# A change to a kernel

A Trainium2 kernel in Tile. Each change is traced through the code before it is run; then its result is given, and at the end why.

## The inputs

From the reference program:

~~~python
D_MODEL = 1024
BATCH = 1
SEQ = 1024
DEPTH = 1
RWKV_WIDTH = D_MODEL // 2
RWKV_HEAD = 64
RWKV_HEADS = RWKV_WIDTH // RWKV_HEAD
DECAY_LORA = 64
AAA_LORA = 64
GATE_LORA = 128
LNX_EPS = 64e-5
DECAY_SCALE = math.exp(-0.5)
SSM_WIDTH = D_MODEL // 2
SSM_GROUP = 16
SSM_GROUPS = SSM_WIDTH // SSM_GROUP
SSM_STATE = 64
D_FF = 4 * D_MODEL
NORM_EPS = 1e-6
SHIFT_COLS = 3 * RWKV_WIDTH + DECAY_LORA + AAA_LORA + GATE_LORA
IN_COLS = SHIFT_COLS + SSM_WIDTH + 2 * D_MODEL
kernel_name = "rwkv7_s5_gated_hybrid"
_first_inputs = setup_inputs
_narrow_inputs = setup_inputs
~~~

The reference program's inputs, by name, type and shape:

~~~text
x: float32 [1, 1024, 1024]
norm1_g: float32 [1, 1024]
w_in: float32 [1, 1024, 4352]
mu_shift: float32 [1, 1792]
k_k: float32 [1, 512]
k_a: float32 [1, 512]
r_k: float32 [1, 8, 64]
w0: float32 [1, 512]
w_decay_up: float32 [1, 64, 512]
a0: float32 [1, 512]
w_aaa_up: float32 [1, 64, 512]
w_gate_up: float32 [1, 128, 512]
lnx_w: float32 [1, 512]
lnx_b: float32 [1, 512]
w_rwkv_proj: float32 [1, 512, 1024]
a_re: float32 [1, 32, 64]
a_im: float32 [1, 32, 64]
log_dt: float32 [1, 32]
b_re: float32 [1, 32, 64, 16]
b_im: float32 [1, 32, 64, 16]
c_re: float32 [1, 32, 16, 64]
c_im: float32 [1, 32, 16, 64]
d_skip: float32 [1, 512]
w_glu: float32 [1, 512, 2048]
b_glu: float32 [1, 2048]
w_out: float32 [1, 1024, 1024]
norm2_g: float32 [1, 1024]
w_ff_up: float32 [1, 1024, 4096]
w_ff_down: float32 [1, 4096, 1024]
norm_f_g: float32 [1024]
~~~

## The kernel

This version passes the check below.

~~~python
import math
from contextlib import ExitStack
import numpy as np
import concourse.bass as bass
import concourse.tile as tile
from concourse import mybir
from concourse._compat import with_exitstack
F32 = mybir.dt.float32
F32R = mybir.dt.float32r
I32 = mybir.dt.int32
AF = mybir.ActivationFunctionType
ALU = mybir.AluOpType
PSUM = bass.MemoryType.PSUM
DRAM = bass.MemoryType.DRAM
DEC = math.exp(-0.5)
MAGIC = 12582912.0
CST = {}
_o = 0
for _n, _w in (("ident", 128), ("bones", 128), ("cmat", 128), ("mAL", 128), ("mLO", 128),
               ("mG2", 64), ("mscan", 520), ("bones2", 2), ("ones", 1), ("mhalf", 8)):
    CST[_n] = (_o, _w)
    _o += _w
NCST = _o
COL = {}
_o = 0
for _n, _w in (("g1", 8), ("mu", 14), ("kk", 4), ("ka", 4), ("rk", 4), ("w0", 4), ("a0", 4),
               ("lnw", 4), ("lnb", 4), ("bglu", 16), ("g2", 8), ("gf", 8)):
    COL[_n] = (_o, _w)
    _o += _w
NCOL = _o
def shape_consts():
    c = np.zeros((128, NCST), np.float32)
    def put(n, a):
        o, w = CST[n]
        c[:, o:o + w] = a
    p = np.arange(128)
    h, t = (p // 64)[:, None], (p % 64)[:, None]
    s, i = (p // 64)[None], (p % 64)[None]
    put("ident", np.eye(128))
    put("bones", h == s)
    put("cmat", np.eye(128) - (h == s) / 64.0)
    put("mAL", (h != s) & (i < t))
    put("mLO", np.where((h == s) & (i < t), np.where(t // 32 == i // 32, -1.0, 1.0), 0.0))
    put("mG2", t <= np.arange(64)[None])
    m = np.ones(520)
    m[::65] = 0
    put("mscan", m[None])
    put("bones2", h == np.arange(2)[None])
    put("ones", 1.0)
    put("mhalf", -0.5)
    return c
def two_pi_parts():
    x = 2 * math.pi
    parts = []
    for _ in range(4):
        e = math.floor(math.log2(abs(x)))
        q = 2.0 ** (e - 9)
        v = math.floor(x / q) * q
        parts.append(v)
        x -= v
    return parts
@with_exitstack
def trunk(ctx, tc, A):
    nc = tc.nc
    PE, V, S, G, SY = nc.tensor, nc.vector, nc.scalar, nc.gpsimd, nc.sync
    def pool(name, bufs=1, space=None, c=None):
        kw = {} if space is None else {"space": space}
        return (c or ctx).enter_context(tc.tile_pool(name=name, bufs=bufs, **kw))
    cp = pool("const")
    wp = pool("wt", 2)
    dr = pool("scratch", 1, DRAM)
    ps_mm = pool("ps_mm", 4, PSUM)
    cst = cp.tile([128, NCST], F32, name="cst")
    SY.dma_start(out=cst, in_=A["cst"])
    col = cp.tile([128, NCOL], F32, name="col")
    SY.dma_start(out=col, in_=A["cols"])
    def K(n):
        o, w = CST[n]
        return cst[:, o:o + w]
    def P(n, i):
        o, w = COL[n]
        return col[:, o + i:o + i + 1]
    def PS(n):
        o, w = COL[n]
        return col[:, o:o + w]
    ident = K("ident")
    def ts(e, out, in0, s1, op0, s2=None, op1=None):
        if op1 is None:
            e.tensor_scalar(out=out, in0=in0, scalar1=s1, scalar2=None, op0=op0)
        else:
            e.tensor_scalar(out=out, in0=in0, scalar1=s1, scalar2=s2, op0=op0, op1=op1)
    def tt(out, a, b, op):
        V.tensor_tensor(out=out, in0=a, in1=b, op=op)
    def stt(out, a, s, b, op0, op1):
        V.scalar_tensor_tensor(out=out, in0=a, scalar=s, in1=b, op0=op0, op1=op1)
    def act(out, in_, f, **kw):
        S.activation(out=out, in_=in_, func=f, **kw)
    M_, A_, B_ = ALU.mult, ALU.add, ALU.subtract
    omu = cp.tile([128, 14], F32, name="omu")
    ts(V, omu, PS("mu"), -1.0, M_, 1.0, A_)
    hw0 = cp.tile([128, 4], F32, name="hw0")
    ts(V, hw0, PS("w0"), 0.5, M_)
    ha0 = cp.tile([128, 4], F32, name="ha0")
    ts(V, ha0, PS("a0"), 0.5, M_)
    hka = cp.tile([128, 4], F32, name="hka")
    ts(V, hka, PS("ka"), 0.5, M_)
    ohka = cp.tile([128, 4], F32, name="ohka")
    ts(V, ohka, PS("ka"), -0.5, M_, 1.0, A_)
    hbg = cp.tile([128, 8], F32, name="hbg")
    ts(V, hbg, col[:, COL["bglu"][0] + 8:COL["bglu"][0] + 16], 0.5, M_)
    rs = [cp.tile([128, 512], F32, name=f"rs{h}") for h in range(2)]
    def load_w(src, n):
        raw = wp.tile([128, n], F32, tag="wraw", name="wraw")
        SY.dma_start(out=raw, in_=src)
        hi = wp.tile([128, n], F32R, tag="whi", name="whi")
        act(hi, raw, AF.Copy)
        lo = wp.tile([128, n], F32R, tag="wlo", name="wlo")
        tt(lo, raw, hi.bitcast(F32), B_)
        return hi, lo
    def mmacc(out, w, nk, rhi, rlo, k0=0):
        hi, lo = w
        for k in range(nk):
            a = slice((k0 + k) * 128, (k0 + k) * 128 + 128)
            PE.matmul(out, lhsT=hi[:, a], rhs=rhi(k), start=(k == 0), stop=False)
            PE.matmul(out, lhsT=hi[:, a], rhs=rlo(k), start=False, stop=False)
            PE.matmul(out, lhsT=lo[:, a], rhs=rhi(k), start=False, stop=(k == nk - 1))
    def mmtile(p, tag="mm"):
        return p.tile([128, 512], F32, tag=tag, name=tag)
    def bcast_tok(get, src, n, psd):
        dup = get().rearrange("p (a b c) -> p a b c", a=4, b=n)
        V.tensor_copy(out=dup, in_=src.unsqueeze(3).to_broadcast([128, 4, n, 128 // n]))
        for j in range(4):
            PE.matmul(psd[:, j * 128:j * 128 + 128], lhsT=dup[:, j].rearrange("p a b -> p (a b)"),
                      rhs=ident, start=True, stop=True)
    def token_stat(pool_, psum_pool, tag, sq, rhs, n, scale, shift, op1):
        p = psum_pool.tile([128, 4, n], F32, tag=tag, name="stat")
        for j in range(4):
            PE.matmul(p[:, j, :], lhsT=sq[:, j * 128:j * 128 + 128], rhs=rhs, start=True, stop=True)
        m = pool_.tile([128, 4, n], F32, tag=f"stat{n}", name="statm")
        ts(V, m, p, scale, M_, shift, op1)
        G.tensor_tensor(out=m, in0=m, in1=K("mhalf")[:, 0:4 * n].rearrange("p (a b) -> p a b", b=n),
                        op=ALU.pow)
        return m
    uD = [dr.tile([128, 8, 128], F32, name=f"uD{i}") for i in range(4)]
    sD = [dr.tile([128, 8, 128], F32, name=f"sD{i}") for i in range(4)]
    yD = [dr.tile([128, 1024], F32, name=f"yD{i}") for i in range(4)]
    zD = {(n, i, h): dr.tile([128, 512], F32, name=f"zD{n}{i}{h}")
          for n in ("rm", "km", "vm") for i in range(4) for h in range(2)}
    eD = [[dr.tile([128, 512], F32, name=f"eD{i}{j}") for i in range(4)] for j in range(2)]
    ybD = [dr.tile([128, 1024], F32, name=f"ybD{i}") for i in range(8)]
    win = ctx.enter_context(ExitStack())
    wc_ = pool("wconst", 1, None, win)
    are_a = wc_.tile([128, 3, 16], F32, name="sa")
    SY.dma_start(out=are_a, in_=A["sa"])
    sct = wc_.tile([128, 2, 256], F32, name="sct")
    SY.dma_start(out=sct, in_=A["sc"])
    dskt = wc_.tile([16, 2, 16], F32, name="dskt")
    SY.dma_start(out=dskt, in_=A["dsk"])
    lora = wc_.tile([128, 512], F32, name="lora")
    SY.dma_start(out=lora, in_=A["lora"])
    wgate = wc_.tile([128, 512], F32, name="wgate")
    SY.dma_start(out=wgate, in_=A["wgate"])
    pwr = wc_.tile([128, 16, 9], F32, name="pwr")
    pwi = wc_.tile([128, 16, 9], F32, name="pwi")
    bbr = wc_.tile([128, 16, 16], F32, name="bbr")
    bbi = wc_.tile([128, 16, 16], F32, name="bbi")
    nci = wc_.tile([128, 16, 16], F32, name="nci")
    mag8 = wc_.tile([128, 16], F32, name="mag8")
    ce1 = wc_.tile([128, 16], F32, name="ce1")
    se1 = wc_.tile([128, 16], F32, name="se1")
    with tc.tile_pool(name="s5prep", bufs=1) as sp:
        cnt = [0]
        sbt = sp.tile([128, 2, 256], F32, name="sbt")
        SY.dma_start(out=sbt, in_=A["sb"])
        def nt(shape=(128, 16), dt=F32):
            cnt[0] += 1
            return sp.tile(list(shape), dt, name=f"sp{cnt[0]}")
        def exp_acc(out, x):
            n, r, q = nt(), nt(), nt()
            ts(V, n, x, 1.4426950408889634, M_, MAGIC, A_)
            ts(V, n, n, -MAGIC, A_)
            hi = 0.693359375
            lo = math.log(2.0) - hi
            stt(r, n, -hi, x, M_, A_)
            stt(r, n, -lo, r, M_, A_)
            ts(V, q, r, 1.0 / 5040, M_)
            for d in (720, 120, 24, 6, 2, 1):
                stt(q, q, 1.0 / d, r, A_, M_)
            ts(V, q, q, 1.0, A_)
            ts(V, n, n, -127.0, ALU.max, 127.0, ALU.min)
            b = nt(dt=I32)
            ts(V, b, n, 127.0, A_, 8388608.0, M_)
            tt(out, q, b.bitcast(F32), M_)
        tp = two_pi_parts()
        def sincos(sn, cs, x):
            m, r, v = nt(), nt(), nt()
            ts(V, m, x, 1.0 / (2 * math.pi), M_, MAGIC, A_)
            ts(V, m, m, -MAGIC, A_)
            stt(r, m, -tp[0], x, M_, A_)
            for q in tp[1:]:
                stt(r, m, -q, r, M_, A_)
            ts(V, r, r, 3.1415925, ALU.min, -3.1415925, ALU.max)
            act(sn, r, AF.Sin)
            ts(V, v, r, -1.0, M_)
            tt(v, v, r, ALU.min)
            ts(V, v, v, math.pi / 2, A_)
            act(cs, v, AF.Sin)
        are, aim, dt, x1, th, mag, sn, cs = [nt() for _ in range(8)]
        exp_acc(dt, are_a[:, 2, :])
        ts(V, are, are_a[:, 0, :], -1e-4, ALU.min)
        V.tensor_copy(out=aim, in_=are_a[:, 1, :])
        tt(x1, dt, are, M_)
        exp_acc(mag, x1)
        tt(th, dt, aim, M_)
        sincos(sn, cs, th)
        th8 = nt()
        ts(V, th8, th, 8.0, M_)
        sincos(se1, ce1, th8)
        tt(mag8, mag, mag, M_)
        tt(mag8, mag8, mag8, M_)
        tt(mag8, mag8, mag8, M_)
        V.memset(pwr[:, :, 0:1], 1.0)
        V.memset(pwi[:, :, 0:1], 0.0)
        abr, abi = pwr[:, :, 1], pwi[:, :, 1]
        tt(abr, mag, cs, M_)
        tt(abi, mag, sn, M_)
        t1, t2 = nt(), nt()
        for k in range(2, 9):
            tt(t1, abr, pwr[:, :, k - 1], M_)
            tt(t2, abi, pwi[:, :, k - 1], M_)
            tt(pwr[:, :, k], t1, t2, B_)
            tt(t1, abr, pwi[:, :, k - 1], M_)
            tt(t2, abi, pwr[:, :, k - 1], M_)
            tt(pwi[:, :, k], t1, t2, A_)
        den, nr, cr, ci = nt(), nt(), nt(), nt()
        tt(t1, are, are, M_)
        tt(t2, aim, aim, M_)
        tt(den, t1, t2, A_)
        V.reciprocal(out=den, in_=den)
        ts(V, nr, abr, -1.0, A_)
        tt(t1, nr, are, M_)
        tt(t2, abi, aim, M_)
        tt(cr, t1, t2, A_)
        tt(cr, cr, den, M_)
        tt(t1, abi, are, M_)
        tt(t2, nr, aim, M_)
        tt(ci, t1, t2, B_)
        tt(ci, ci, den, M_)
        br = sbt[:, 0].rearrange("p (a b) -> p a b", b=16)
        bi = sbt[:, 1].rearrange("p (a b) -> p a b", b=16)
        crb = cr.unsqueeze(2).to_broadcast([128, 16, 16])
        cib = ci.unsqueeze(2).to_broadcast([128, 16, 16])
        u1 = nt((128, 16, 16))
        tt(bbr, br, crb, M_)
        tt(u1, bi, cib, M_)
        tt(bbr, bbr, u1, B_)
        tt(bbi, bi, crb, M_)
        tt(u1, br, cib, M_)
        tt(bbi, bbi, u1, A_)
        ts(V, nci.rearrange("p a b -> p (a b)"), sct[:, 1], -1.0, M_)
        ce, se, xx, yy = [nt((128, 16, 128)) for _ in range(4)]
        V.memset(ce[:, :, 0:1], 1.0)
        V.memset(se[:, :, 0:1], 0.0)
        V.tensor_copy(out=ce[:, :, 1], in_=ce1)
        V.tensor_copy(out=se[:, :, 1], in_=se1)
        k = 1
        while k < 127:
            n = min(k, 127 - k)
            d = slice(k + 1, k + 1 + n)
            o = slice(1, 1 + n)
            ck = ce[:, :, k:k + 1].to_broadcast([128, 16, n])
            sk = se[:, :, k:k + 1].to_broadcast([128, 16, n])
            x, y = xx[:, :, 0:n], yy[:, :, 0:n]
            tt(x, ck, ce[:, :, o], M_)
            tt(y, sk, se[:, :, o], M_)
            tt(ce[:, :, d], x, y, B_)
            tt(x, ck, se[:, :, o], M_)
            tt(y, sk, ce[:, :, o], M_)
            tt(se[:, :, d], x, y, A_)
            k += n
        for i in range(4):
            SY.dma_start(out=eD[0][i], in_=ce[:, 4 * i:4 * i + 4, :].rearrange("p a b -> p (a b)"))
            SY.dma_start(out=eD[1][i], in_=se[:, 4 * i:4 * i + 4, :].rearrange("p a b -> p (a b)"))
    crr = sct[:, 0].rearrange("p (a b) -> p a b", b=16)
    cii = sct[:, 1].rearrange("p (a b) -> p a b", b=16)
    ps_sm = pool("ps_sm", 4, PSUM, win)
    s2p = pool("s2", 16, None, win)
    w1 = pool("w1", 1, None, win)
    w2 = pool("w2", 2, None, win)
    def s2(dt=F32):
        return s2p.tile([128, 512], dt, tag="s2", name="s2")
    def wdup():
        return w1.tile([128, 512], F32, tag="dup", name="dup")
    def sm(shape=(128, 512)):
        return ps_sm.tile(list(shape), F32, tag="sm", name="sm")
    carry = w1.tile([128, 14], F32, name="carry")
    abd = w1.tile([128, 8, 128], F32, name="abd")
    rbd = w1.tile([128, 8, 128], F32, name="rbd")
    BK = w1.tile([128, 8, 2, 64], F32, name="BK")
    G.memset(abd, 0.0)
    G.memset(rbd, 0.0)
    swp = w1.tile([128, 8, 65], F32, name="swp")
    G.memset(swp[:, :, 0:1], 0.0)
    Bt, Tbd, SC = [], [], []
    for i in range(2):
        b = w1.tile([128, 8, 3, 128], F32, name=f"Bt{i}")
        Bt.append(b)
        t = w1.tile([128, 8, 128], F32, name=f"Tbd{i}")
        G.memset(t, 0.0)
        Tbd.append(t)
    for i in range(4):
        SC.append(w1.tile([128, 64], F32, name=f"SC{i}"))
    def make_xg(h, xp, get, want_norm):
        hi, lo = [], []
        acc = w1.tile([128, 512], F32, tag="xacc", name="xacc") if want_norm else None
        for k in range(8):
            x = xp.tile([128, 512], F32, tag="xraw", name="xraw")
            SY.dma_start(out=x, in_=A["xT"][k, :, h * 512:h * 512 + 512])
            a, b = get(F32R), get(F32R)
            act(a, x, AF.Copy, scale=P("g1", k))
            stt(b, x, P("g1", k), a.bitcast(F32), M_, B_)
            hi.append(a)
            lo.append(b)
            if want_norm:
                if k == 0:
                    act(acc, x, AF.Square)
                else:
                    act(x, x, AF.Square)
                    tt(acc, acc, x, A_)
        return hi, lo, acc
    def norm_rstd(acc, out, p, get, pp, tag):
        m = token_stat(p, pp, tag, acc, K("ones"), 1, 1.0 / 1024, 1e-6, A_)
        pb = pp.tile([128, 512], F32, tag=tag, name="rsb")
        bcast_tok(get, m, 1, pb)
        S.copy(out=out, in_=pb)
    xg = {}
    def zcol(ct, h):
        hi, lo = xg[h]
        w = load_w(A["w_in"][ct], 1024)
        p = mmtile(ps_mm)
        mmacc(p, w, 8, lambda k: hi[k], lambda k: lo[k])
        return p
    def zmix(ct, h, out):
        p = zcol(ct, h)
        z = w2.tile([128, 513], F32, tag="z", name="z")
        tt(z[:, 1:513], p, rs[h], M_)
        if h == 0:
            G.memset(z[:, 0:1], 0.0)
            G.tensor_copy(out=carry[:, ct:ct + 1], in_=z[:, 512:513])
        else:
            G.tensor_copy(out=z[:, 0:1], in_=carry[:, ct:ct + 1])
        act(out, z[:, 1:513], AF.Copy, scale=omu[:, ct:ct + 1])
        stt(out, z[:, 0:512], P("mu", ct), out, M_, A_)
    la, sg = {}, {}
    def z_lora(h):
        la[h] = w2.tile([128, 512], F32, tag="la", name="la")
        zmix(12, h, la[h])
        act(la[h][0:64], la[h][0:64], AF.Tanh)
        sg[h] = w2.tile([128, 512], F32, tag="sg", name="sg")
        zmix(13, h, sg[h])
        act(sg[h], sg[h], AF.Tanh, scale=0.5)
        ts(V, sg[h], sg[h], 0.5, M_, 0.5, A_)
    def z_hp(hp, h):
        for n, ct in (("rm", hp), ("km", 4 + hp), ("vm", 8 + hp)):
            t = w2.tile([128, 512], F32, tag="zo", name="zo")
            zmix(ct, h, t)
            SY.dma_start(out=zD[n, hp, h], in_=t)
    def z_u(i, h):
        p = zcol(14 + i, h)
        ut = w2.tile([128, 8, 64], F32, tag="z", name="ut")
        tt(ut, p.rearrange("p (c s) -> p s c", s=8), rs[h].rearrange("p (c s) -> p s c", s=8), M_)
        G.dma_start(out=uD[i][:, :, h * 64:h * 64 + 64], in_=ut)
    lo64, hi64 = slice(0, 64), slice(64, 128)
    halves = ((lo64, 0), (hi64, 1))
    class U:
        pass
    def stage1(hp, h, slot):
        u = U()
        u.hp, u.h, u.slot = hp, h, slot
        rkv = []
        for n in ("km", "rm", "vm"):
            t = w1.tile([128, 512], F32, tag=n, name=n)
            SY.dma_start(out=t, in_=zD[n, hp, h])
            rkv.append(t)
        k, r, v = rkv
        cs = slice(hp * 128, hp * 128 + 128)
        B = Bt[slot]
        def c8(t):
            return t.rearrange("p (c i) -> p c i", i=64)
        pw, pa = sm(), sm()
        PE.matmul(pw, lhsT=lora[0:64, cs], rhs=la[h][0:64], start=True, stop=True)
        PE.matmul(pa, lhsT=lora[64:128, cs], rhs=la[h][64:128], start=True, stop=True)
        act(swp[:, :, 1:65], c8(pw), AF.Tanh, scale=0.5, bias=hw0[:, hp:hp + 1])
        ts(V, swp[:, :, 1:65], swp[:, :, 1:65], 0.5, M_, 0.5, A_)
        Wi = w1.tile([128, 8, 65], F32, tag="Wi", name="Wi")
        V.tensor_tensor_scan(out=Wi.rearrange("p a b -> p (a b)"), data0=K("mscan"),
                             data1=swp.rearrange("p a b -> p (a b)"), initial=0.0, op0=M_, op1=A_)
        Wp = w1.tile([128, 8, 65], F32, tag="Wp", name="Wp")
        act(Wp, Wi, AF.Exp, scale=-DEC)
        act(Wi, Wi, AF.Exp, scale=DEC)
        u.WC = w2.tile([128, 8], F32, tag="WC", name="WC")
        S.copy(out=u.WC, in_=Wp[:, :, 64])
        a = w1.tile([128, 512], F32, tag="a", name="a")
        act(a, pa, AF.Tanh, scale=0.5, bias=ha0[:, hp:hp + 1])
        km = w1.tile([128, 512], F32, tag="kmod", name="kmod")
        act(km, a, AF.Identity, scale=hka[:, hp:hp + 1], bias=ohka[:, hp:hp + 1])
        act(a, a, AF.Copy, scale=0.5, bias=0.5)
        sq = w1.tile([128, 512], F32, tag="sq", name="sq")
        act(sq, k, AF.Square, scale=P("kk", hp))
        m = token_stat(w2, ps_sm, "sm", sq, K("bones2"), 2, 1.0, 1e-24, ALU.max)
        pi = sm()
        bcast_tok(wdup, m, 2, pi)
        kkn = w1.tile([128, 512], F32, tag="kkn", name="kkn")
        stt(kkn, k, P("kk", hp), pi, M_, M_)
        tt(km, k, km, M_)
        tt(a, kkn, a, M_)
        rk = w1.tile([128, 512], F32, tag="sq", name="rk")
        stt(rk, r, P("rk", hp), km, M_, M_)
        for x, w, o in ((kkn, Wp, 0), (a, Wi, 1), (km, Wi, 1), (r, Wp, 1)):
            tt(c8(x), w[:, :, o:o + 64], c8(x), M_)
        for s, q in halves:
            S.copy(out=abd[s, :, q * 64:q * 64 + 64], in_=c8(kkn)[s])
        for s, q in halves:
            S.copy(out=BK[s, :, q, :], in_=c8(a)[s])
            S.copy(out=BK[s, :, 1 - q, :], in_=c8(km)[s])
        for s, q in halves:
            S.copy(out=rbd[s, :, q * 64:q * 64 + 64], in_=c8(r)[s])
            S.copy(out=B[s, :, 2 * q, 0:64], in_=c8(r)[s])
            tt(B[s, :, 2 * q, 64:128], ident[s, q * 64:q * 64 + 64].unsqueeze(1).to_broadcast([64, 8, 64]),
               u.WC[s].unsqueeze(2).to_broadcast([64, 8, 64]), M_)
        pbn = sm()
        PE.matmul(pbn, lhsT=K("bones"), rhs=rk, start=True, stop=True)
        u.bv = w2.tile([128, 512], F32, tag="bv", name="bv")
        tt(u.bv, pbn, v, M_)
        u.St = w2.tile([128, 8, 128], F32, tag="St", name="St")
        pv = sm((128, 8, 64))
        for c in range(8):
            PE.matmul(pv[0:64, c, :], lhsT=v[:, c * 64:c * 64 + 64], rhs=ident[:, 64:128], start=True, stop=True)
            PE.matmul(pv[64:128, c, :], lhsT=v[:, c * 64:c * 64 + 64], rhs=ident[:, 0:64], start=True, stop=True)
        S.copy(out=u.St[0:64, :, 64:128], in_=pv[0:64])
        S.copy(out=u.St[64:128, :, 0:64], in_=pv[64:128])
        for s, q in halves:
            d = u.St[s, 0, q * 64:q * 64 + 64]
            if h == 0:
                G.memset(d, 0.0)
            else:
                S.copy(out=d, in_=SC[hp][s])
        u.AL = w2.tile([128, 8, 128], F32, tag="AL", name="AL")
        u.LO = w2.tile([128, 8, 128], F32, tag="LO", name="LO")
        def mk(n, w=128):
            return K(n).unsqueeze(1).to_broadcast([128, 4, w])
        for b in range(2):
            b4 = slice(4 * b, 4 * b + 4)
            g1 = sm((128, 4, 128))
            for c in range(4):
                PE.matmul(g1[:, c, :], lhsT=abd[:, 4 * b + c, :],
                          rhs=BK[:, 4 * b + c].rearrange("p a b -> p (a b)"), start=True, stop=True)
            tt(u.LO[:, b4, :], g1, mk("mLO"), M_)
            tt(u.AL[:, b4, :], g1, mk("mAL"), M_)
            ta = sm((128, 4, 128))
            for c in range(4):
                PE.transpose(ta[:, c, :], abd[:, 4 * b + c, :], ident)
            for s, q in halves:
                S.copy(out=u.AL[s, b4, q * 64:q * 64 + 64], in_=ta[s, :, q * 64:q * 64 + 64])
        for s4 in range(4):
            p0 = s4 * 32
            SY.dma_start(out=LD[slot][s4].rearrange("c t i -> t c i"), in_=u.LO[p0:p0 + 32, :, p0:p0 + 32])
        for b in range(2):
            b4 = slice(4 * b, 4 * b + 4)
            g2 = sm((128, 4, 2, 64))
            for c in range(4):
                PE.matmul(g2[:, c].rearrange("p a b -> p (a b)"),
                          lhsT=BK[:, 4 * b + c].rearrange("p a b -> p (a b)"),
                          rhs=rbd[:, 4 * b + c, :], start=True, stop=True)
            for s, q in halves:
                mm_ = K("mG2")[s].unsqueeze(1).unsqueeze(1).to_broadcast([64, 4, 2, 64])
                tt(B[s, b4, 1 - q:3 - q, 0:64], g2[s], mm_, M_)
        wc = u.WC.unsqueeze(2).to_broadcast([128, 8, 128])
        bkf = BK.rearrange("p c a b -> p c (a b)")
        tt(bkf, bkf, wc, M_)
        for b in range(2):
            b4 = slice(4 * b, 4 * b + 4)
            tb = sm((128, 4, 2, 64))
            for c in range(4):
                PE.transpose(tb[:, c].rearrange("p a b -> p (a b)"), bkf[:, 4 * b + c, :], ident)
            for s, q in halves:
                S.copy(out=B[s, b4, 1 - q:3 - q, 64:128], in_=tb[s])
        return u
    LD = [[dr.tile([8, 32, 32], F32, name=f"LD{i}{j}") for j in range(4)] for i in range(2)]
    TD = [[dr.tile([8, 32, 32], F32, name=f"TD{i}{j}") for j in range(4)] for i in range(2)]
    def inverse(us):
        n = 32 * len(us)
        Mt = w1.tile([64, 32, 32], F32, tag="Mt", name="Mt")
        tmp = w1.tile([64, 256], F32, tag="Mtmp", name="Mtmp")
        for i, u in enumerate(us):
            for s4 in range(4):
                p0 = i * 32 + s4 * 8
                SY.dma_start(out=Mt[p0:p0 + 8], in_=LD[u.slot][s4])
        for i in range(1, 31):
            m = 31 - i
            tv = tmp[:, 0:m * i].rearrange("p (a b) -> p a b", b=i)
            lo_ = Mt[:, i + 1:32, i:i + 1].to_broadcast([64, m, i])
            ti = Mt[:, i:i + 1, 0:i].to_broadcast([64, m, i])
            tt(tv, lo_, ti, M_)
            tt(Mt[:, i + 1:32, 0:i], Mt[:, i + 1:32, 0:i], tv, A_)
        mf = Mt.rearrange("p a b -> p (a b)")
        V.memset(mf[:, 0:1024:33], 1.0)
        for i, u in enumerate(us):
            for s4 in range(4):
                p0 = i * 32 + s4 * 8
                SY.dma_start(out=TD[u.slot][s4], in_=Mt[p0:p0 + 8])
                q0 = s4 * 32
                SY.dma_start(out=Tbd[u.slot][q0:q0 + 32, :, q0:q0 + 32],
                            in_=TD[u.slot][s4].rearrange("c t i -> t c i"))
    def stage2(u):
        hp, h, B, T = u.hp, u.h, Bt[u.slot], Tbd[u.slot]
        py = sm()
        for b in range(2):
            b4 = slice(4 * b, 4 * b + 4)
            pp = sm((128, 4, 128))
            for c in range(4):
                PE.matmul(pp[:, c, :], lhsT=T[:, 4 * b + c, :], rhs=B[:, 4 * b + c, 1, :], start=True, stop=True)
            P1 = w1.tile([128, 4, 128], F32, tag="P1", name="P1")
            S.copy(out=P1, in_=pp)
            pq = sm((128, 4, 128))
            for c in range(4):
                PE.matmul(pq[:, c, :], lhsT=u.LO[:, 4 * b + c, :], rhs=P1[:, c, :], start=True, stop=True)
            tt(P1, P1, pq, B_)
            px = sm((128, 4, 128))
            for c in range(4):
                PE.matmul(px[:, c, :], lhsT=T[:, 4 * b + c, :], rhs=P1[:, c, :], start=True, stop=True)
            X = w1.tile([128, 4, 128], F32, tag="X", name="X")
            S.copy(out=X, in_=px)
            Z = []
            for s, q in halves:
                po = sm((128, 4, 128))
                for c in range(4):
                    PE.matmul(po[:, c, :], lhsT=u.AL[s, 4 * b + c, :], rhs=X[s, c, :], start=True, stop=True)
                z = w1.tile([128, 4, 128], F32, tag=f"Z{q}", name=f"Z{q}")
                tt(z, B[:, b4, 2 * q, :], po, B_)
                Z.append(z)
            for c in range(4):
                cc = 4 * b + c
                psn = sm((128, 64))
                for s, q in halves:
                    PE.matmul(psn[s], lhsT=Z[q][:, c, 64:128], rhs=u.St[:, cc, q * 64:q * 64 + 64],
                              start=True, stop=True)
                for s, q in halves:
                    dst = u.St[s, cc + 1, q * 64:q * 64 + 64] if cc < 7 else SC[hp][s]
                    S.copy(out=dst, in_=psn[s])
                for s, q in halves:
                    PE.matmul(py[s, cc * 64:cc * 64 + 64], lhsT=u.St[:, cc, q * 64:q * 64 + 64],
                              rhs=Z[q][:, c, 0:64], start=True, stop=True)
        ysb = w1.tile([128, 512], F32, tag="sq", name="ysb")
        S.copy(out=ysb, in_=py)
        pc = sm()
        PE.matmul(pc, lhsT=K("cmat"), rhs=ysb, start=True, stop=True)
        act(ysb, pc, AF.Square)
        yc = w1.tile([128, 512], F32, tag="kkn", name="yc")
        act(yc, pc, AF.Copy, scale=P("lnw", hp))
        m = token_stat(w2, ps_sm, "sm", ysb, K("bones2"), 2, 1.0 / 64, 64e-5, A_)
        pr = sm()
        bcast_tok(wdup, m, 2, pr)
        tt(yc, yc, pr, M_)
        stt(yc, yc, P("lnb", hp), u.bv, A_, A_)
        pg = sm()
        PE.matmul(pg, lhsT=wgate[:, hp * 128:hp * 128 + 128], rhs=sg[h], start=True, stop=True)
        tt(yc, yc, pg, M_)
        G.dma_start(out=yD[hp][:, h * 512:h * 512 + 512], in_=yc)
    def s5(qd):
        js = slice(4 * qd, 4 * qd + 4)
        def v4(t):
            return t.rearrange("p (j a b) -> p j a b", j=4, b=16)
        def v3(t):
            return t.rearrange("p (j a) -> p j a", j=4)
        def pb(t, k0):
            return t[:, js, k0:k0 + 8].unsqueeze(3).to_broadcast([128, 4, 8, 16])
        def xb(t):
            return t[:, js, :].unsqueeze(2).to_broadcast([128, 4, 8, 16])
        ug = []
        for g2 in range(2):
            t = s2()
            for q in range(8):
                SY.dma_start(out=v3(t)[q * 16:q * 16 + 16],
                             in_=uD[qd].rearrange("(j g c) s k -> g s c j k", g=2, c=16)[g2, 7 - q])
            ug.append(v3(t))
        Wr, Wm, Cr, Cm, t1 = s2(), s2(), s2(), s2(), s2()
        tt(v4(Wr), pb(pwr, 0), xb(bbr), M_)
        tt(v4(t1), pb(pwi, 0), xb(bbi), M_)
        tt(Wr, Wr, t1, B_)
        tt(v4(Wm), pb(pwr, 0), xb(bbi), M_)
        tt(v4(t1), pb(pwi, 0), xb(bbr), M_)
        tt(Wm, Wm, t1, A_)
        tt(v4(Cr), pb(pwr, 1), xb(crr), M_)
        tt(v4(t1), pb(pwi, 1), xb(cii), M_)
        tt(Cr, Cr, t1, B_)
        tt(v4(Cm), pb(pwi, 1), xb(crr), M_)
        tt(v4(t1), pb(pwr, 1), xb(cii), M_)
        stt(Cm, Cm, -1.0, t1, M_, B_)
        vl = []
        for W in (Wr, Wm):
            p = sm((128, 4, 128))
            for j in range(4):
                PE.transpose(p[:, j, :], v3(W)[:, j, :], ident)
            t = s2()
            S.copy(out=t, in_=p.rearrange("p a b -> p (a b)"))
            vl.append(v3(t))
        toep = []
        for s, g2 in halves:
            p = sm((128, 4, 128))
            for j in range(4):
                jj = 4 * qd + j
                PE.matmul(p[0:16, j, 0:16], lhsT=bbr[s, jj, :], rhs=crr[s, jj, :], start=True, stop=False)
                PE.matmul(p[0:16, j, 0:16], lhsT=bbi[s, jj, :], rhs=nci[s, jj, :], start=False, stop=True)
                PE.matmul(p[0:16, j, 16:128], lhsT=bbr[s, jj, :], rhs=v3(Cr)[s, j, 0:112], start=True, stop=False)
                PE.matmul(p[0:16, j, 16:128], lhsT=bbi[s, jj, :], rhs=v3(Cm)[s, j, 0:112], start=False, stop=True)
            st = s2()
            S.copy(out=st[0:16], in_=p[0:16].rearrange("p a b -> p (a b)"))
            td = w2.tile([16, 4, 16], F32, tag="td", name="td")
            tt(td, ident[0:16, 0:16].unsqueeze(1).to_broadcast([16, 4, 16]),
               dskt[:, g2, js].unsqueeze(2).to_broadcast([16, 4, 16]), M_)
            tt(v3(st)[0:16, :, 0:16], v3(st)[0:16, :, 0:16], td, A_)
            t = s2()
            G.memset(t, 0.0)
            for q in range(8):
                SY.dma_start(out=v3(t)[q * 16:q * 16 + 16, :, (7 - q) * 16:128],
                             in_=v3(st)[0:16, :, 0:(q + 1) * 16])
            toep.append(v3(t))
        ce_, se_ = s2(), s2()
        SY.dma_start(out=ce_, in_=eD[0][qd])
        SY.dma_start(out=se_, in_=eD[1][qd])
        ce, se = v3(ce_), v3(se_)
        pv = []
        for i in range(2):
            p = sm((128, 4, 128))
            for j in range(4):
                for s, g2 in halves:
                    PE.matmul(p[s, j, :], lhsT=vl[i][:, j, g2 * 64:g2 * 64 + 64], rhs=ug[g2][:, j, :],
                              start=True, stop=True)
            pv.append(p)
        hr, hm, tc_ = s2(), s2(), s2()
        tt(v3(hr), ce, pv[0], M_)
        tt(v3(tc_), se, pv[1], M_)
        tt(hr, hr, tc_, A_)
        tt(v3(hm), ce, pv[1], M_)
        tt(v3(tc_), se, pv[0], M_)
        tt(hm, hm, tc_, B_)
        for t in (hr, hm):
            for j in range(4):
                V.tensor_tensor_scan(out=v3(t)[:, j, :], data0=mag8[:, 4 * qd + j:4 * qd + j + 1].to_broadcast([128, 128]),
                                     data1=v3(t)[:, j, :], initial=0.0, op0=M_, op1=A_)
        Xr, Xm = s2(), s2()
        n = slice(0, 127)
        d = slice(1, 128)
        hr3, hm3, tc3 = v3(hr), v3(hm), v3(tc_)
        for X, a, b, op in ((Xr, hr3, hm3, B_), (Xm, hm3, hr3, A_)):
            V.memset(v3(X)[:, :, 0:1], 0.0)
            tt(v3(X)[:, :, d], ce[:, :, n], a[:, :, n], M_)
            tt(tc3[:, :, n], se[:, :, n], b[:, :, n], M_)
            tt(v3(X)[:, :, d], v3(X)[:, :, d], tc3[:, :, n], op)
        for s, g2 in halves:
            p = sm((128, 4, 128))
            for j in range(4):
                PE.matmul(p[:, j, :], lhsT=toep[g2][:, j, :], rhs=ug[g2][:, j, :], start=True, stop=False)
                PE.matmul(p[:, j, :], lhsT=v3(Cr)[s, j, :], rhs=v3(Xr)[s, j, :], start=False, stop=False)
                PE.matmul(p[:, j, :], lhsT=v3(Cm)[s, j, :], rhs=v3(Xm)[s, j, :], start=False, stop=True)
            ys = s2()
            act(ys, p.rearrange("p a b -> p (a b)"), AF.Gelu)
            for q in range(8):
                SY.dma_start(out=sD[qd].rearrange("(j g c) s k -> g s c j k", g=2, c=16)[g2, q],
                             in_=v3(ys)[q * 16:q * 16 + 16])
    def glu():
        sh, sl = {}, {}
        for h in range(2):
            for k in range(4):
                raw = w2.tile([128, 8, 64], F32, tag="z", name="sraw")
                SY.dma_start(out=raw, in_=sD[k][:, :, h * 64:h * 64 + 64])
                rv = raw.rearrange("p s c -> p c s")
                a, b = s2(F32R), s2(F32R)
                av = a.rearrange("p (c s) -> p c s", s=8)
                bv = b.rearrange("p (c s) -> p c s", s=8)
                act(av, rv, AF.Copy)
                tt(bv, rv, av.bitcast(F32), B_)
                sh[k, h], sl[k, h] = a, b
        for m in range(8):
            wa = load_w(A["w_glu"][m], 512)
            wb = load_w(A["w_glu"][8 + m], 512)
            for h in range(2):
                pa, pb = mmtile(ps_mm), mmtile(ps_mm)
                mmacc(pb, wb, 4, lambda k: sh[k, h], lambda k: sl[k, h])
                mmacc(pa, wa, 4, lambda k: sh[k, h], lambda k: sl[k, h])
                g = w2.tile([128, 512], F32, tag="z", name="gg")
                act(g, pb, AF.Tanh, scale=0.5, bias=hbg[:, m:m + 1])
                act(g, g, AF.Copy, scale=0.5, bias=0.5)
                stt(g, pa, P("bglu", m), g, A_, M_)
                G.dma_start(out=ybD[m][:, h * 512:h * 512 + 512], in_=g)
    def rwkv(pr, h):
        us = [stage1(2 * pr + i, h, i) for i in range(2)]
        inverse(us)
        for u in us:
            stage2(u)
    def zprep(h):
        hi, lo, acc = make_xg(h, w2, s2, True)
        xg[h] = (hi, lo)
        norm_rstd(acc, rs[h], w1, wdup, ps_sm, "sm")
        z_lora(h)
    zprep(0)
    z_hp(0, 0)
    z_hp(1, 0)
    rwkv(0, 0)
    z_hp(2, 0)
    z_hp(3, 0)
    rwkv(1, 0)
    for i in range(4):
        z_u(i, 0)
    zprep(1)
    for hp in range(4):
        z_hp(hp, 1)
    rwkv(0, 1)
    for i in range(4):
        z_u(i, 1)
    rwkv(1, 1)
    for qd in range(4):
        s5(qd)
    glu()
    win.close()
    mg = ctx.enter_context(ExitStack())
    ps2 = pool("ps2", 4, PSUM, mg)
    kx = pool("kx", 32, None, mg)
    m1 = pool("m1", 1, None, mg)
    m2 = pool("m2", 2, None, mg)
    def kxt(dt=F32R):
        return kx.tile([128, 512], dt, tag="kx", name="kx")
    for h in range(2):
        hi, lo, _ = make_xg(h, m2, kxt, False)
        xg[h] = (hi, lo)
    yh, yl = {}, {}
    for hp in range(4):
        for h in range(2):
            raw = m2.tile([128, 512], F32, tag="xraw", name="yraw")
            SY.dma_start(out=raw, in_=yD[hp][:, h * 512:h * 512 + 512])
            yh[hp, h] = m1.tile([128, 512], F32R, tag="y", bufs=16, name=f"yh{hp}{h}")
            act(yh[hp, h], raw, AF.Copy)
            yl[hp, h] = m1.tile([128, 512], F32R, tag="y", bufs=16, name=f"yl{hp}{h}")
            tt(yl[hp, h], raw, yh[hp, h].bitcast(F32), B_)
    mh, ml = {}, {}
    for m in range(8):
        wa = load_w(A["w_in"][18 + m], 1024)
        th = {}
        for h in range(2):
            p = mmtile(ps_mm)
            mmacc(p, wa, 8, lambda k: xg[h][0][k], lambda k: xg[h][1][k])
            t = m2.tile([128, 512], F32, tag="tha", name="tha")
            tt(t, p, rs[h], M_)
            act(t, t, AF.Tanh, scale=0.5)
            th[0, h] = t
        wb = load_w(A["w_in"][26 + m], 1024)
        for h in range(2):
            p = mmtile(ps_mm)
            mmacc(p, wb, 8, lambda k: xg[h][0][k], lambda k: xg[h][1][k])
            t = m2.tile([128, 512], F32, tag="thb", name="thb")
            tt(t, p, rs[h], M_)
            act(t, t, AF.Tanh, scale=0.5)
            yb = m2.tile([128, 512], F32, tag="xraw", name="yb")
            SY.dma_start(out=yb, in_=ybD[m][:, h * 512:h * 512 + 512])
            stt(t, t, 1.0, yb, A_, M_)
            th[1, h] = t
        wpj = load_w(A["w_proj"][m], 512)
        for h in range(2):
            p = mmtile(ps_mm)
            mmacc(p, wpj, 4, lambda k: yh[k, h], lambda k: yl[k, h])
            t = th[0, h]
            stt(t, t, 1.0, p, A_, M_)
            tt(t, t, th[1, h], A_)
            mh[m, h] = m1.tile([128, 512], F32R, name=f"mh{m}{h}")
            act(mh[m, h], t, AF.Copy, scale=0.5)
            ml[m, h] = m1.tile([128, 512], F32R, name=f"ml{m}{h}")
            stt(ml[m, h], t, 0.5, mh[m, h].bitcast(F32), M_, B_)
    x2D = [dr.tile([128, 1024], F32, name=f"x2D{i}") for i in range(8)]
    acc2 = [m1.tile([128, 512], F32, tag="y", bufs=16, name=f"acc2{h}") for h in range(2)]
    for m in range(8):
        w = load_w(A["w_out"][m], 1024)
        for h in range(2):
            p = mmtile(ps_mm)
            mmacc(p, w, 8, lambda k: mh[k, h], lambda k: ml[k, h])
            x = m2.tile([128, 512], F32, tag="xraw", name="xraw2")
            SY.dma_start(out=x, in_=A["xT"][m, :, h * 512:h * 512 + 512])
            tt(x, x, p, A_)
            G.dma_start(out=x2D[m][:, h * 512:h * 512 + 512], in_=x)
            if m == 0:
                act(acc2[h], x, AF.Square)
            else:
                sq = m2.tile([128, 512], F32, tag="tha", name="sq2")
                act(sq, x, AF.Square)
                tt(acc2[h], acc2[h], sq, A_)
    for h in range(2):
        norm_rstd(acc2[h], rs[h], m1, lambda: kxt(F32), ps2, "b")
    mg.close()
    ff = ctx.enter_context(ExitStack())
    ps3 = pool("ps3", 4, PSUM, ff)
    f1 = pool("f1", 1, None, ff)
    f2 = pool("f2", 2, None, ff)
    fh = pool("fh", 6, None, ff)
    ya = {}
    x2h, x2l = {}, {}
    for m in range(8):
        for h in range(2):
            t = f1.tile([128, 512], F32, name=f"y{m}{h}")
            SY.dma_start(out=t, in_=x2D[m][:, h * 512:h * 512 + 512])
            ya[m, h] = t
            x2h[m, h] = f1.tile([128, 512], F32R, name=f"xh{m}{h}")
            act(x2h[m, h], t, AF.Copy, scale=P("g2", m))
            x2l[m, h] = f1.tile([128, 512], F32R, name=f"xl{m}{h}")
            stt(x2l[m, h], t, P("g2", m), x2h[m, h].bitcast(F32), M_, B_)
    def up(g):
        hid = []
        for i in range(4):
            w = load_w(A["w_up"][4 * g + i], 1024)
            hh = fh.tile([128, 1024], F32R, tag="hh", name="hh")
            hl = fh.tile([128, 1024], F32R, tag="hl", name="hl")
            for h in range(2):
                p = mmtile(ps_mm)
                mmacc(p, w, 8, lambda k: x2h[k, h], lambda k: x2l[k, h])
                r = f2.tile([128, 512], F32, tag="r", name="r")
                act(r, p, AF.Relu)
                tt(r, r, rs[h], M_)
                tt(r, r, r, M_)
                s = slice(h * 512, h * 512 + 512)
                act(hh[:, s], r, AF.Copy)
                tt(hl[:, s], r, hh[:, s].bitcast(F32), B_)
            hid.append((hh, hl))
        return hid
    def down(g, hid):
        for mp in range(4):
            w = load_w(A["w_dn"][g, mp], 1024)
            for mi in range(2):
                m = 2 * mp + mi
                for h in range(2):
                    s = slice(h * 512, h * 512 + 512)
                    p = mmtile(ps3, "b")
                    mmacc(p, w, 4, lambda k: hid[k][0][:, s], lambda k: hid[k][1][:, s], k0=4 * mi)
                    tt(ya[m, h], ya[m, h], p, A_)
    for g in range(8):
        hid = up(g)
        down(g, hid)
    for h in range(2):
        acc = f1.tile([128, 512], F32, tag="facc", name="facc")
        for m in range(8):
            if m == 0:
                act(acc, ya[m, h], AF.Square)
            else:
                sq = f2.tile([128, 512], F32, tag="r", name="sq3")
                act(sq, ya[m, h], AF.Square)
                tt(acc, acc, sq, A_)
        rf = f1.tile([128, 512], F32, tag="rf", name="rf")
        norm_rstd(acc, rf, f1, lambda: f2.tile([128, 512], F32, tag="r", name="dup"), ps3, "b")
        for m in range(8):
            stt(ya[m, h], ya[m, h], P("gf", m), rf, M_, M_)
            SY.dma_start(out=A["outT"][m, :, h * 512:h * 512 + 512], in_=ya[m, h])
def _pack_k(w, nt):
    k, n = w.shape
    return np.ascontiguousarray(
        w.reshape(k // 128, 128, nt, n // nt).transpose(2, 1, 0, 3)).reshape(nt, 128, -1)
def _cols(v):
    return v.reshape(-1, 128).T
def layout(inp):
    g = {k: np.asarray(v) for k, v in inp.items()}
    L = {k: (v if k == "norm_f_g" else v[0]) for k, v in g.items()}
    a = {}
    a["xT"] = np.ascontiguousarray(L["x"].T).reshape(8, 128, 1024)
    a["w_in"] = _pack_k(L["w_in"], 34)
    a["w_glu"] = _pack_k(L["w_glu"], 16)
    a["w_proj"] = _pack_k(L["w_rwkv_proj"], 8)
    a["w_out"] = _pack_k(L["w_out"], 8)
    a["w_up"] = _pack_k(L["w_ff_up"], 32)
    a["w_dn"] = np.ascontiguousarray(
        L["w_ff_down"].reshape(8, 4, 128, 4, 2, 128).transpose(0, 3, 2, 4, 1, 5)).reshape(8, 4, 128, 1024)
    a["cst"] = shape_consts()
    a["cols"] = np.concatenate([_cols(L[n].reshape(-1)) for n in (
        "norm1_g", "mu_shift", "k_k", "k_a", "r_k", "w0", "a0", "lnx_w", "lnx_b", "b_glu",
        "norm2_g", "norm_f_g")], axis=1)
    a["lora"] = np.concatenate([L["w_decay_up"], L["w_aaa_up"]], axis=0)
    a["wgate"] = L["w_gate_up"]
    def st(v):
        return v.reshape(16, 2, 64).transpose(1, 2, 0).reshape(128, 16)
    a["sa"] = np.stack([st(L["a_re"]), st(L["a_im"]),
                        st(np.repeat(L["log_dt"][:, None], 64, axis=1))], axis=1)
    def st3(v):
        return v.reshape(16, 2, 64, 16).transpose(1, 2, 0, 3).reshape(128, 256)
    a["sb"] = np.stack([st3(L["b_re"]), st3(L["b_im"])], axis=1)
    a["sc"] = np.stack([st3(L["c_re"].transpose(0, 2, 1)), st3(L["c_im"].transpose(0, 2, 1))], axis=1)
    a["dsk"] = L["d_skip"].reshape(16, 2, 16).transpose(2, 1, 0)
    return {k: np.ascontiguousarray(v) for k, v in a.items()}
def build(arrays):
    import concourse.bacc as bacc
    nc = bacc.Bacc("TRN2", target_bir_lowering=False, num_devices=1)
    args = {n: nc.dram_tensor(f"in_{n}", v.shape, F32, kind="ExternalInput").ap() for n, v in arrays.items()}
    args["outT"] = nc.dram_tensor("outT", (8, 128, 1024), F32, kind="ExternalOutput").ap()
    with tile.TileContext(nc) as tc:
        trunk(tc, args)
    return nc
def kernel(**inputs):
    from concourse.bass_utils import run_bass_kernel_spmd
    arrays = layout(inputs)
    nc = build(arrays)
    r = run_bass_kernel_spmd(nc, [{f"in_{n}": v for n, v in arrays.items()}], core_ids=[0])
    out = r.results[0]["outT"].reshape(1024, 1024).T
    return np.ascontiguousarray(out)[None]
~~~

## The check

Each version is built for the chip and then run in the instruction-level simulator with its race detector on. The run must end, and the outputs must be finite and agree with the reference within bounds. A version can fail by a data race, a semaphore race, a deadlock, NaN or inf, wrong values, a read of memory that it has not written, or a refusal by the build. The simulator fills memory that was never written with NaN and refuses most reads of bytes that still belong to an earlier tile. Tile gives a tile its slot at its first write; tiles of one tag take their slots in the order in which the code first writes them, while other ready work may be reordered; a deadlock over slots is found when the kernel is built. The race detector takes semaphore waits and drains, with what follows from them, as order. Queue order serves between TensorE's matmuls and transposes, except in the row-tile case below; on another engine it does not order a compute instruction's write after an earlier compute instruction's read, whatever the distance. It also counts as data races, when nothing orders them, two engines on one PSUM bank and 32-partition quadrant, reads included; two matmuls from different row tiles of one tiling mode into one bank and quadrant; and two Pool instructions in which different Q7 cores both read or both write the same 16 partitions, the cores being counted from each operand's start partition. A wait on an engine's compute instruction covers its earlier compute instructions. Most reads of SBUF or PSUM bytes last written under another tensor's name are refused, padding included.

## Change 1, to the kernel above

~~~diff
--- before.py
+++ after.py
@@ -702,7 +702,7 @@
     def zprep(h):
         hi, lo, acc = make_xg(h, w2, s2, True)
         xg[h] = (hi, lo)
-        norm_rstd(acc, rs[h], w1, wdup, ps_sm, "sm")
+        norm_rstd(acc, rs[h], w1, lambda: acc, ps_mm, "mm")
         z_lora(h)
     zprep(0)
     z_hp(0, 0)
~~~

### Trace

1. The diff has one hunk, in `zprep`. Of the arguments of `norm_rstd`, `get` changes from `wdup` (pool `w1`, tag "dup") to `lambda: acc` (pool `w1`, tag "xacc"). The PSUM pool and tag change from `ps_sm`/"sm" to `ps_mm`/"mm". The statistic tile `[128, 4, 1]` and the broadcast tile `pb` `[128, 512]` therefore go into the four "mm" slots. The calls run for h = 0 and h = 1.

2. Does the lambda bind the right tile? `acc` inside it is the local of `zprep`, the tile that `make_xg(..., True)` returned, and `bcast_tok` calls `get()` once before `zprep` returns. `want_norm` is True, so it is not None. It is `[128, 512]` F32, the same shape and dtype that `wdup()` gave, so `rearrange("p (a b c) -> p a b c", a=4, b=1)` yields `[128, 4, 1, 128]`. That matches `src.unsqueeze(3).to_broadcast([128, 4, 1, 128])`. Binding and shape hold.

3. Is `acc` overwritten while its sums are still needed? `token_stat` issues four matmuls with `lhsT=sq[:, j*128:j*128+128]`, for j = 0 (columns 0..127) to j = 3 (384..511). `ts(V, m, p, ...)` reads all four columns of `p`, so it comes after all four. `G.tensor_tensor(out=m, in0=m, ...)` follows, then `V.tensor_copy(out=dup, in_=src...)`, whose source is that `m`. The overwrite thus sits behind PE → V → G → V through true data dependencies, each with a wait generated from the tile history. Nothing later in `make_xg` or `z_lora` reads `acc` as a sum of squares.

4. The older accesses of `acc` on V also need an order: `tt(acc, acc, x, A_)` at k = 7 reads and writes it before the copy writes it. The matmuls wait for that add, and the copy follows the matmuls by step 3. Queue order on V is not what carries this.

5. Are the values the same? The copy fills all 512 columns with `m[p, j]`. Then `matmul(psd[:, j*128:...], lhsT=dup[:, j], rhs=ident)` gives out[i, t] = m[t, j] for every i, as with the separate buffer. The copy writes every element before PE reads it, under the name "xacc", so no byte is stale or foreign.

6. PSUM space: "mm" has 4 slots and its other tiles are `[128, 512]` F32, 2048 bytes, one bank. The statistic tile uses 16 bytes of a one-bank slot. `ps_mm` 4 + `ps_sm` 4 = 8 banks, unchanged. Two live tiles never share a bank, so V's read of the statistic and later PE writes into other slots do not meet.

7. Accumulation bits: the Trainium skill's PSUM page states that a `first_mm` write clears the bits of its whole bank on the quadrants written. The four statistic matmuls all use `start=True, stop=True` and do not accumulate, and likewise the four of `pb`. The next tile in such a slot opens with `start=(k == 0)` in `mmacc`. No open group loses its bits.

8. Could the slot order lock up? For h = 0 the "mm" order is stat, `pb`, then `zcol(12)` and `zcol(13)`; the first two take empty slots. `pb` frees after `S.copy(out=rs[0])`, which the `zmix` reads of `rs[h]` need; it precedes them. For h = 1, stat follows the four `z_u(i, 0)` tiles. Those need `xg[0]`, weights, `rs[0]` and "z" slots, none of which depends on `zprep(1)`.

9. The new `acc` of h = 1 takes the single "xacc" slot, which frees after the four broadcast matmuls of h = 0, long earlier in code. The `s2` slots for `xg[1]` free as `z_u(3, 0)` finishes; its "mm" tile precedes the h = 1 statistic, so the chain points one way.

10. "dup" and "sm": `stage1` and `stage2` still use `wdup` and `sm()`, now without the two norm tiles in their sequences. Removing entries adds no wait. The later `norm_rstd` calls pass their own `get`, `ps2` or `ps3`, and are untouched. `ps_mm` remains open throughout.

11. Weighing: the riskiest access is the in-place write of `acc` by `V.tensor_copy`. It is closed by its source `m`, which comes from `ts(V, m, p, ...)` after all four reading matmuls. Slots, banks and values close as well. The forecast is a pass.

Verdict before the run: it passes the check (chance of passing: 95 in 100).

### Result

The version passed the check.

## Why change 1 passed

A near version deadlocked:

~~~text
DeadlockException: Deadlock detected!
Tile td_5001 (needed by I-5002, InstTensorTensor from kernel.py::93) is waiting for a slot of tag 'td' (without tag= or offset=, a tile's tag is its name) of pool 'w2' (bufs=2); all of that tag's slots are held by td_4793, td_4825.
Tile wraw_663 (needed by I-664, InstDMACopy from kernel.py::114) is waiting for a slot of tag 'wraw' (without tag= or offset=, a tile's tag is its name) of pool 'wt' (bufs=2); all of that tag's slots are held by wraw_585, wraw_624.
[cut]
~~~

From that version to this one:

~~~diff
--- before.py
+++ after.py
@@ -703,5 +703,5 @@
         hi, lo, acc = make_xg(h, w2, s2, True)
         xg[h] = (hi, lo)
-        norm_rstd(acc, rs[h], w1, s2, ps_mm, "mm")
+        norm_rstd(acc, rs[h], w1, lambda: acc, ps_mm, "mm")
         z_lora(h)
     zprep(0)
~~~

The easiest place to break is the buffer that `get()` hands to `bcast_tok`, because it is requested while the whole `s2` pool is occupied. `make_xg` takes 8 `hi` and 8 `lo` tiles, filling `s2p = pool("s2", 16, None, win)`. They are kept in `xg[h]` until the last `zcol` of that half.

The near version asked `s2` for a 17th tile. That tile must wait for an `xg[0]` slot, whose readers run through `z_u(3, 0)`. Their "mm" tiles come after `pb`, and `zmix` needs `rs[0]`, which needs that 17th tile: a cycle. The message fits. `wraw_663` waits because the weight matmuls stall, and `td_5001` likely waits because `st` in `s5` needs an `s2` slot. The printed part names no `s2` tile, so this cycle comes from the code.

`lambda: acc` requests no slot: the buffer is already held. The rule is Tile's: a slot is given at first write, in code order within a tag.

Reuse is safe because `V.tensor_copy(out=dup, in_=src...)` depends on `m`. `m` comes from `ts(V, m, p, scale, M_, shift, op1)`, after all four matmuls that read `acc`. Both versions share `ps_mm`, "mm", so that move alone is not the fault.

On a chip. No chip run of this version is shown, and a pass in the simulator leaves that open.

The trace in hindsight. The forecast was right. Step 3 decided the data side: the overwrite of `acc` follows its four readers through `p` and `m`. Steps 8 and 9 decided the slot side, with `pb` ahead of `zcol(12)` in "mm" and "xacc" free before h = 1. The trace did not spell out that `s2` is full with 16 tiles at this point, which is the contrast with the near version, but the pass did not rest on it. The result settles, for the simulator only, the in-place write and the sharing of "mm". No step rested on left-out lines.

To carry over. When a scratch buffer's source is changed to another pool or to a live tile, count that pool's slots held at the request and check whether their release needs the result. For a reused tile, also find what puts every old read before the overwrite: a data dependency, as here, or the wait that Tile generates from the tile history.
